# A change to a kernel

A Trainium2 kernel in raw Bass. Each change is traced through the code before it is run; then its result is given, and at the end why.

## The inputs

From the reference program:

~~~python
D_MODEL = 1024
BATCH = 1
SEQ = 512
DEPTH = 1
SSM_CH = 16
D_SSM = 512
SSM_GROUPS = D_SSM // SSM_CH
SSM_STATE = 64
N_HEADS = 8
HEAD_DIM = 64
D_ATTN = N_HEADS * HEAD_DIM
D_MIX = D_SSM + D_ATTN
IDX_HEADS = 8
IDX_DIM = 64
TOPK_MAX = 256
Q_BLOCK = 128
D_FF = 2816
CONV_W = 3
ROPE_THETA = 10000.0
EPS = 1e-6
D_IN_PROJ = D_SSM + 3 * D_ATTN + IDX_HEADS * IDX_DIM + IDX_DIM + IDX_HEADS
kernel_name = "hymba_s5_dsa_convffn_adaln"
~~~

The reference program's inputs, by name, type and shape:

~~~text
x: float32 [1, 512, 1024]
c: float32 [1, 1024]
positions: int32 [1, 512]
w_ada: float32 [1, 1024, 6144]
b_ada: float32 [1, 6144]
norm_mix: float32 [1, 1024]
w_in: float32 [1, 1024, 2632]
ssm_log_dt: float32 [1, 32]
ssm_a_re: float32 [1, 32, 64]
ssm_a_im: float32 [1, 32, 64]
ssm_b_re: float32 [1, 32, 64, 16]
ssm_b_im: float32 [1, 32, 64, 16]
ssm_c_re: float32 [1, 32, 16, 64]
ssm_c_im: float32 [1, 32, 16, 64]
ssm_d: float32 [1, 512]
ssm_w_glu: float32 [1, 512, 512]
ssm_b_glu: float32 [1, 512]
q_norm: float32 [1, 64]
k_norm: float32 [1, 64]
out_norm_ssm: float32 [1, 512]
out_norm_attn: float32 [1, 512]
w_out: float32 [1, 1024, 1024]
norm_ffn: float32 [1, 1024]
w_up: float32 [1, 1024, 5632]
conv_w: float32 [1, 3, 5632]
conv_b: float32 [1, 5632]
w_down: float32 [1, 2816, 1024]
~~~

## The kernel

This version passes the check below. Parts that the changes do not touch are left out, as marked.

~~~python
import math
from contextlib import ExitStack
import numpy as np
import concourse.bass as bass
from concourse import mybir
F32 = mybir.dt.float32
F32R = mybir.dt.float32r
I32 = mybir.dt.int32
ALU = mybir.AluOpType
ACT = mybir.ActivationFunctionType
AX = mybir.AxisListType.X
P = 128
SEQ, D_MODEL = 512, 1024
TT, KD = SEQ // P, D_MODEL // P
HEADS, HD = 8, 64
HALF = HD // 2
CH, GROUPS, STATE = 16, 32, 64
GP = GROUPS // 2
GH = GP // 2
NG = 2 * GH
CHUNK = 8
NCH = SEQ // CHUNK
# ... lines 23 to 50 left out
ADA_DVE = (8, 6)
X_BANKS = (6, 7, 4)
# ... lines 53 to 59 stand in the diff
S5_LAST_G = 21
GELU_AT = {17: 0, 20: 1}
ADA_STEPS = {21: 1, 22: 1, 23: 1, 24: 3, 25: 2, 26: 2, 27: 2}
# ... lines 63 to 72 stand in the diff
LO_DVE = U_GLU
def layer(nc, x, c, positions, w_ada, b_ada, norm_mix, w_in, ssm_log_dt, ssm_a_re, ssm_a_im, ssm_b_re,
          ssm_b_im, ssm_c_re, ssm_c_im, ssm_d, ssm_w_glu, ssm_b_glu, q_norm, k_norm, out_norm_ssm,
# ... lines 76 to 82 stand in the diff
        def sem(name):
            return ctx.enter_context(nc.semaphore(name))
        bank = [ctx.enter_context(nc.psum_tensor(f"bank{i}", [P, 512], F32)) for i in range(8)]
# ... lines 86 to 89 left out
        ident = sb("ident", [P, P])
# ... lines 91 to 97 left out
        wi = sb("wi", [P, TT, HEADS])
        stat = sb("stat", [P, 640])
        up32 = sb("up32", [P, 2, 512])
# ... lines 101 to 104 left out
        s5_mem = sb("s5_mem", [P, 8192])
        mixer = ExitStack()
        arena = sb("arena", [P, ARENA], stack=mixer)
        def cut(a, *shape):
            n = math.prod(shape)
            assert a + n <= ARENA
            v = arena[:, a:a + n]
            names = "abcd"[:len(shape)]
            if len(shape) == 1:
                return v
            return v.rearrange(f"p ({' '.join(names)}) -> p {' '.join(names)}",
                               **{k: s for k, s in zip(names, shape)})
# ... lines 117 to 125 left out
        bias = [cut(21160, P)] + score[1:]
        rope = cut(22440, 6, TT, HD)
# ... lines 128 to 134 stand in the diff
        ada_first_acc = cut(16384, 2, 2, 512)
        halves = [[cut(a, 2, D_MODEL) for a in (26024, 28072)],
                  [s5_mem[:, a:a + 2048].rearrange("p (k n) -> p k n", k=2) for a in (2048, 6144)],
                  [cut(a, 2, D_MODEL) for a in (0, 2048)], [cut(a, 2, D_MODEL) for a in (4096, 14336)]]
        ada_late = [halves[i] for i in (0, 1, 0, 0, 2, 3)]
        gate2_w = [cut(3072, 4, D_MODEL), cut(7168, 4, D_MODEL)]
        gate1_row, gate2_row = cut(13056, D_MODEL), cut(26024, D_MODEL)
# ... lines 142 to 155 stand in the diff
        turn_part = [cut(17408, 512), cut(17920, 512)]
        s5_p = cut(18688, 24, GP)
# ... lines 158 to 171 stand in the diff
        chunk_rows = xh[0:NCH, :, :].rearrange("c a n -> c (a n)")
        chunk_in = chunk_rows.rearrange("c (i n) -> c i n", i=CHUNK)
        group_in = xh[NCH:2 * NCH, :, :].rearrange("c a n -> c (a n)").rearrange("c (g m) -> c g m", g=GROUPS)
# ... lines 175 to 213 left out
        S = {n: sem(n) for n in (
# ... lines 215 to 222 left out
            "logit_ready", "prob_ready", "prob_turned", "prob_t_ready", "pv_done", "y_attn_ready", "u_loaded",
# ... lines 224 to 238 stand in the diff
        def unit_view(buf, n, *shape):
            k, m = shape
            return buf[:, slot(n), 0:k * m].rearrange("p (k m) -> p k m", k=k)
        def turned_state(E, link, half, part, spare):
            by_group = lambda v: v.rearrange("p (g c) -> p g c", g=GH)[:, :, 0:NCH - 1]
            gs = slice(GH * half, GH * (half + 1))
            a, b = (by_group(s5_t[half][:, r, :]) for r in range(2))
            e1, e2 = turn[:, 0, gs, 0:NCH - 1], turn[:, 1, gs, 0:NCH - 1]
            x, z = s5_x[half][:, part, :, 1:NCH], by_group(spare)
# ... lines 248 to 251 left out
        def source_of_v(E, link, half, part):
            gs = slice(GH * half, GH * (half + 1))
            vt, t1 = s5_vt[half], vt_part.rearrange("p (g j h) -> p g j h", g=GH, j=CHUNK)
# ... lines 255 to 263 left out
            else:
                link(E.tensor_tensor(t1, bi, pr, ALU.mult))
                E.tensor_tensor(vt[:, 1], vt[:, 1], t1, ALU.add).then_inc(S["vt_ready"], 1)
        block = ctx.enter_context(nc.Block())
        @block.sync
        def _(sp):
            def load(dst, src, s):
                sp.dma_start(dst, src).then_inc(S[s], 16)
            def unit(n, dst, src):
                if n >= 2:
                    sp.wait_ge(S["lo_ready"], n - 1)
                sp.dma_start(dst, src).then_inc(S[f"raw_loaded{slot(n)}"], 16)
# ... lines 276 to 290 left out
            for n0 in (U_QI, U_K, U_Q, U_U, U_V):
# ... lines 292 to 296 left out
                if n0 == U_QI:
                    sp.wait_ge(S["ada_acc_ready"], 1)
                    load(tail_raw, w_in_k[:, :, 2560:2560 + TAIL], "tail_raw")
                    for i, bsrc in enumerate((ssm_b_re, ssm_b_im)):
                        load(s5_b[:, i], bsrc[0].rearrange("(g q) p h -> (q p) g h", q=2), "s5_loaded")
                if n0 == U_K:
                    sp.wait_ge(S["x_t_ready"], KD)
                    for i, csrc in enumerate((ssm_c_re, ssm_c_im)):
                        for q in range(2):
                            load(c_rows[:, i, :, q, :], csrc[0].rearrange("(a g) h p -> (g h) a p", a=4), "c_rows_loaded")
                if n0 == U_V:
                    for t in range(TT):
                        sp.wait_ge(S["proj_read"], 12 + t + 1)
                        sp.dma_start(u_dram[t * P:(t + 1) * P, :], v_tok[:, t, :]).then_inc(S["u_stored"], 16)
            sp.wait_ge(S["c_t"], 1)
            sp.wait_ge(S["u_stored"], 16 * TT)
            load(chunk_rows, u_dram.rearrange("(c i) n -> c (i n)", i=CHUNK), "u_loaded")
            unit(U_GLU, unit_view(w_raw, U_GLU, 4, 512), ssm_w_glu[0].rearrange("(k p) n -> p k n", p=P))
            w_out_k = w_out[0].rearrange("(k p) n -> p k n", p=P)
            def out_unit(n):
# ... lines 317 to 333 stand in the diff
                load(y_ssm[:, :, ns], y_dram.rearrange("(a p) n -> p a n", p=P)[:, :, ns], f"y_loaded{half}")
            for half in range(2):
                for part in range(2):
                    sp.wait_ge(S[f"s5_state{half}{part}"], 1)
            sp.wait_ge(S["y_mm"], 2)
            later_ada(0, (0,))
            y_load(0)
            sp.wait_ge(S["y_mm"], 4)
# ... lines 342 to 344 left out
            load(gate1_row, b_ada[0, 2048:3072].partition_broadcast(P), "gate1_row")
            out_unit(1)
            sp.wait_ge(S["ada_used"], 1)
# ... lines 348 to 350 left out
            sp.wait_ge(S["ada_used"], 3)
            later_ada(3)
            out_unit(2)
            sp.wait_ge(S["y_attn_ready"], TT)
            later_ada(4)
            out_unit(3)
            sp.wait_ge(S["ada_used"], 4)
            later_ada(5)
            w_up_k = w_up[0].rearrange("(k p) (s n) -> p k s n", p=P, s=2)
            def up_units(j):
                for kh in range(2):
                    sp.wait_ge(S["lo_ready"], j * 2 + (U_UP + kh - 1))
# ... lines 363 to 367 left out
            sp.wait_ge(S["ada_used"], 6)
# ... lines 369 to 373 left out
            with sp.Fori(0, FT // 2 - 1, 2) as j:
                for i in range(2):
                    sp.wait_ge(S["lo_ready"], j + (U_DOWN + i - 1))
# ... lines 377 to 380 left out
            sp.wait_ge(S["lo_ready"], UNITS - 2)
# ... lines 382 to 386 left out
            for t in range(TT):
                for nb in range(2):
                    sp.wait_ge(S["sum_ready"], 2 * t + nb + 1)
                    sp.dma_start(out_rows[:, t, 512 * nb:512 * nb + 512], xh[:, t, 512 * nb:512 * nb + 512]
                                 ).then_inc(S["stored"], 16)
            sp.wait_ge(S["stored"], 16 * 2 * TT)
# ... lines 393 to 398 left out
        def _(pool):
            G = nc.gpsimd
            chain = [0]
            def link(ins):
                chain[0] += 1
                ins.then_inc(S["pool_chain"], 1)
                pool.wait_ge(S["pool_chain"], chain[0])
# ... lines 406 to 417 stand in the diff
            def future(t):
                pool.wait_ge(S["relu_used"], HEADS * t)
# ... lines 420 to 422 left out
            def weigh_lags(half):
                gs = slice(GH * half, GH * (half + 1))
                w = lag_w[half]
                t1 = up32[:].rearrange("p a n -> p (a n)").rearrange("p (g l h) -> p g l h", g=GH, l=CHUNK)
# ... lines 427 to 435 stand in the diff
                G.tensor_tensor(o_i, cr, ni, ALU.mult)
                link(G.tensor_tensor(t1, ci, pr, ALU.mult))
                G.tensor_tensor(o_i, o_i, t1, ALU.add).then_inc(S["lag_w_ready"], 1)
                pool.wait_ge(S["lag_w_ready"], half + 1)
            def turn_step(n):
                w1, w2, w3, w4, q1, q2 = (s5_p[:, i] for i in (20, 21, 22, 23, 4, 5))
                if n == 1:
                    pool.wait_ge(S["s5_params"], 1)
# ... lines 444 to 446 left out
                    G.tensor_copy(w3, s5_p[:, 17])
                    link(G.tensor_copy(w4, s5_p[:, 18]))
                t1, t2 = (v[:, 0:GP * n].rearrange("p (g c) -> p g c", g=GP) for v in turn_part)
                a_r, a_i = turn[:, 0, :, 0:n], turn[:, 1, :, 0:n]
                o_r, o_i = turn[:, 0, :, n:2 * n], turn[:, 1, :, n:2 * n]
                f_r, f_i = (v.unsqueeze(2).broadcast_to([P, GP, n]) for v in (w3, w4))
                G.tensor_tensor(o_r, a_r, f_r, ALU.mult)
                G.tensor_tensor(t1, a_i, f_i, ALU.mult)
                G.tensor_tensor(o_i, a_r, f_i, ALU.mult)
# ... lines 456 to 459 left out
                G.tensor_tensor(o_r, o_r, t1, ALU.subtract)
                ins = G.tensor_tensor(o_i, o_i, t2, ALU.add)
                if 2 * n == NCH:
                    ins.then_inc(S["turn_ready"], 1)
                    return
                G.tensor_tensor(w3, w1, w2, ALU.subtract)
# ... lines 466 to 472 stand in the diff
                    link(G.tensor_tensor(o_i, a_r, a_i, ALU.mult))
                    G.tensor_tensor(o_r, w1, w2, ALU.subtract)
                    link(G.tensor_tensor(o_i, o_i, o_i, ALU.add))
                lr, li = (vec_cols[:, a:a + GP] for a in (C_ARE, C_AIM))
                lb_r, lb_i, den, n1 = (s5_p[:, i] for i in (10, 11, 14, 15))
                pool.wait_ge(S["s5_sin"], 1)
                G.tensor_tensor(lb_r, mag, cos_t, ALU.mult)
                link(G.tensor_tensor(lb_i, mag, sin_t, ALU.mult))
# ... lines 481 to 484 left out
                link(G.tensor_tensor(n1, lb_r, ones[:, 0:GP], ALU.subtract))
# ... lines 486 to 493 left out
                for n in (1, 2, 4):
                    a_r, a_i = power[:, 0, 1:n + 1, :], power[:, 1, 1:n + 1, :]
                    b_r, b_i = (power[:, i, n, :].unsqueeze(1).broadcast_to([P, n, GP]) for i in range(2))
                    o_r, o_i = (power[:, i, n + 1:2 * n + 1, :] for i in range(2))
# ... lines 498 to 505 left out
                for j in range(CHUNK):
                    G.tensor_copy(power_back[:, :, j, :], power[:, :, CHUNK - 1 - j, :])
                pool.wait_ge(S["s5_loaded"], 32)
                pool.wait_ge(S["rot_ready"], 5)
                by_channel = lambda v: v.unsqueeze(2).broadcast_to([P, GP, CH])
                G.tensor_tensor(s5_bb[:, 0], s5_b[:, 0], by_channel(cf_r), ALU.mult)
                G.tensor_tensor(bb_part[0], s5_b[:, 1], by_channel(cf_i), ALU.mult)
                G.tensor_tensor(s5_bb[:, 1], s5_b[:, 0], by_channel(cf_i), ALU.mult)
                link(G.tensor_tensor(bb_part[1], s5_b[:, 1], by_channel(cf_r), ALU.mult))
                G.tensor_tensor(s5_bb[:, 0], s5_bb[:, 0], bb_part[0], ALU.subtract)
                G.tensor_tensor(s5_bb[:, 1], s5_bb[:, 1], bb_part[1], ALU.add).then_inc(S["s5_bb_ready"], 1)
                square(ur, ui, cos_t, sin_t)
                square(w3, w4, ur, ui)
                square(ur, ui, w3, w4)
                link(G.tensor_tensor(r8, mag, mag, ALU.mult))
                link(G.tensor_tensor(r8, r8, r8, ALU.mult))
# ... lines 522 to 542 stand in the diff
            turn_step(32)
            future(3)
            pool.wait_ge(S["turn_ready"], 1)
            pool.wait_ge(S["vt_ready"], 1)
            for part in range(3):
                source_of_v(G, link, 1, part)
            pool.wait_ge(S["rot_ready"], 9)
# ... lines 550 to 555 stand in the diff
            pool.wait_ge(S["s5_state10"], 1)
            pool.wait_ge(S["s5_state11"], 1)
# ... lines 558 to 571 left out
        def _(act):
            chain = [0]
            def link(ins):
                chain[0] += 1
                ins.then_inc(S["act_chain"], 1)
                act.wait_ge(S["act_chain"], chain[0])
# ... lines 578 to 583 left out
            def load(dst, src, s):
                act.dma_start(dst, src).then_inc(S[s], 16)
            rows = lambda v, n: v.rearrange("(a p) -> a p", a=n)
# ... lines 587 to 592 left out
            load(vec_rows[64:68, 0, :], rows(out_norm_ssm[0], 4), "rows_loaded")
            load(vec_rows[68:72, 0, :], rows(out_norm_attn[0], 4), "rows_loaded")
            load(vec_rows[0:88, 1, :], conv_w[0, 0:2, :].rearrange("j (a p) -> (j a) p", p=P), "rows_loaded")
            load(vec_rows[0:44, 2, :], rows(conv_w[0, 2, :], 44), "rows_loaded")
            load(vec_rows[44:88, 2, :], rows(conv_b[0], 44), "rows_loaded")
# ... lines 598 to 606 left out
            nc.scalar.activation(vec_cols[:], bank[4][:, 0:296], ACT.Copy).then_inc(S["vec_cols_ready"], 1)
            act.wait_ge(S["rstd_x_ready"], 1)
# ... lines 609 to 621 stand in the diff
                    act.dma_start(pos_i, positions[0].rearrange("(a p) -> p a", p=P), allow_slow_non_contiguous=True
                                  ).then_inc(S["pos_loaded"], 16)
                    load(inv_bc, inv_freq[0].partition_broadcast(P), "bc_loaded")
# ... lines 625 to 633 stand in the diff
                if k >= 2:
                    act.wait_ge(S["act_in_ready"], k - 1)
                nc.scalar.activation(up32[:, k % 2, :], bank[X_BANKS[k % 3]][:], ACT.Identity, scale=scale1[:, k:k + 1],
# ... lines 637 to 667 left out
            nc.scalar.activation(s5_p[:, 8:10], s5_p[:, 6:8], ACT.Sin).then_inc(S["s5_sin"], 1)
# ... lines 669 to 674 left out
            for r in range(2):
                for q in range(2):
                    hp = slice(64 * q, 64 * q + 64)
# ... lines 678 to 736 left out
            for t in range(2):
                act.wait_ge(S["v_mm"], t + 1)
# ... lines 739 to 742 left out
            for i in range(2):
                gs = slice(NG * i, NG * (i + 1))
                nc.scalar.activation(
                    group_in[:, gs, :].rearrange("c g (i h) -> c g i h", i=CHUNK),
                    chunk_in.rearrange("c i (g h) -> c g i h", g=GROUPS)[:, gs], ACT.Copy).then_inc(S["u_grouped"], 1)
            def s5(stage, half, part):
# ... lines 749 to 753 left out
                if stage == "glu":
# ... lines 755 to 758 left out
                    nc.scalar.activation(up32[:, t % 2, :], bank[6 + t % 2][:], ACT.Tanh, scale=0.5).then_inc(S["tanh_z"], 1)
                    return
                if stage == "values":
                    t = half
                    act.wait_ge(*((S["v_mm"], 3) if t == 2 else (S["weights_used"], U_V + 2)))
                    nc.scalar.activation(v_tok[:, t, :], bank[4 + t][:], ACT.Copy).then_inc(S["proj_read"], 1)
                    return
                for b in range(2):
                    i = 2 * part + b
                    src = bank[6 + b]
                    if stage == "V":
                        act.wait_ge(S["v_t"], 4 * half + i + 1)
                        nc.scalar.activation(s5_v[half][:, 2 * i:2 * i + 2],
                                             src[:].rearrange("p (g r n) -> p g r n", g=2, r=2), ACT.Copy
# ... lines 773 to 786 stand in the diff
                        g = GH * half + 4 * i
                        for q in range(2):
                            ins = nc.scalar.activation(
                                chunk_in.rearrange("c i (g q h) -> c q g i h", q=2, h=CH)[:, q, g:g + 4],
                                src[NCH * q:NCH * (q + 1), :].rearrange("c (g i h) -> c g i h", g=4, i=CHUNK), ACT.Copy)
                        ins.then_inc(S["y_read"], 1)
                if stage == "y":
                    ns = slice(256 * half, 256 * half + 256)
                    act.wait_ge(S["y_read"], 2 * half + 2)
                    act.dma_start(y_dram.rearrange("(c i) n -> c i n", i=CHUNK)[:, :, ns], chunk_in[:, :, ns]
                                  ).then_inc(S[f"y_stored{half}"], 16)
            def turned_probs(i):
                t = i // HEADS
# ... lines 800 to 826 left out
            for i in range(ATT_UNITS):
# ... lines 828 to 833 left out
                if i in GELU_AT:
                    half = GELU_AT[i]
                    ns = slice(256 * half, 256 * half + 256)
                    act.wait_ge(S[f"y_loaded{half}"], 16)
# ... lines 838 to 846 stand in the diff
            turned_probs(ATT_UNITS - 1)
# ... lines 848 to 897 left out
            def up_out(j):
# ... lines 899 to 914 left out
                for q in range(2):
                    act.wait_ge(S["ff32_ready"], j * 2 + (q + 1))
                    nc.scalar.activation(ff_hi[:, bass.ds(j * 2 + q, 1), :].rearrange("p a t -> p (a t)"),
                                         up32[:, q, :], ACT.Copy).then_inc(S["ff_hi_ready"], 1)
# ... lines 919 to 924 left out
        def _(dve):
            V = nc.vector
            count = {}
            def link(ins, s="dve_chain"):
                count[s] = count.get(s, 0) + 1
                ins.then_inc(S[s], 1)
                dve.wait_ge(S[s], count[s])
# ... lines 932 to 934 left out
            def signal(ins, s):
                count[s] = count.get(s, 0) + 1
                ins.then_inc(S[s], 1)
# ... lines 938 to 973 left out
            V.tensor_copy(vec_rows[32:32 + GP, 3, :].rearrange("g (q p) -> g q p", q=2),
                          dt_rows[32:32 + GP, :].unsqueeze(2).broadcast_to([GP, 2, 64])).then_inc(S["dt_spread"], 1)
            def ada(half, ks):
                for k in ks:
                    if k % 4 == 0:
                        dve.wait_ge(S[f"ada_first_loaded{2 * half + k // 4}"], 32)
                    dst, src = ada_first_acc[:, half], ada_first[:, half, k]
# ... lines 981 to 993 left out
            def late_ada(n, steps=range(4)):
                acc = ada_late_acc[n // 2]
                for k in steps:
                    src = ada_late[n][k // 2][:, k % 2, :] if n < 6 else gate2_w[n - 6][:, k, :]
# ... lines 998 to 1021 left out
            def split(k, s, ready):
                n = k
# ... lines 1024 to 1030 stand in the diff
            sin_t, cos_t = s5_p[:, 8], s5_p[:, 9]
            lb_r, lb_i, cf_r, cf_i, den, n1, n2, ur, ui, r8, w1, w2, w3, w4 = (s5_p[:, i] for i in range(10, 24))
            for k in range(KD):
# ... lines 1034 to 1036 left out
                elif k == 3:
# ... lines 1038 to 1042 left out
                    for i in range(2):
                        link(V.tensor_tensor(ang[:, :, HALF * i:HALF * (i + 1)], pos_f.unsqueeze(2).broadcast_to([P, TT, HALF]),
                                             inv_bc.unsqueeze(1).broadcast_to([P, TT, HALF]), ALU.mult))
# ... lines 1046 to 1115 left out
            def top_k(rounds, ending):
                for tiles in rounds:
                    dve.wait_ge(S["future_set"], tiles[-1])
                    after = [marked(V.max(top8[t % 2], score[t])) for t in tiles]
                    for n, t in enumerate(tiles):
                        dve.wait_ge(S["dve_chain"], after[n])
                        after[n] = marked(V.match_replace(score[t], top8[t % 2], score[t], TAKEN))
                    dve.wait_ge(S["dve_chain"], after[-1])
                for t in ending:
                    link(V.tensor_scalar(bias[t], score[t], TAKEN, MASK, ALU.not_equal, ALU.mult))
# ... lines 1126 to 1161 left out
            dve.wait_ge(S["s5_bb_ready"], 1)
            for part in range(3):
                source_of_v(V, link, 0, part)
            def logits(i):
                t = i // HEADS
# ... lines 1167 to 1169 left out
                signal(V.tensor_tensor_reduce(out=logit[:, i % LOGITS, 0:KEYS[t]], in0=bank[i % 2][:, 0:KEYS[t]], in1=bias[t],
                                              scale=q_scale[:, i:i + 1], scalar=3.0e38, op0=ALU.add, op1=ALU.min,
                                              accum_out=neg_max[:, i:i + 1]), "logit_ready")
            def heads_out(t):
                dve.wait_ge(S["pv_done"], HEADS * (t + 1))
                w = slice(HEADS * t, HEADS * (t + 1))
                link(V.reciprocal(rinv[:, w], psum_p[:, w]))
# ... lines 1177 to 1188 stand in the diff
                er, ei = flat(turn[:, 0, gs]), flat(turn[:, 1, gs])
                zr, zi = s5_z
                t1, t2 = s5_t[half][:, 0, :], s5_t[half][:, 1, :]
                if part == 0:
                    dve.wait_ge(S["turn_ready"], 1)
                    dve.wait_ge(S["state_mm"], half + 1)
# ... lines 1195 to 1200 left out
                    link(V.tensor_tensor(t2, sr, ei, ALU.mult), "state_read")
# ... lines 1202 to 1209 left out
                    link(V.tensor_tensor_scan(t2, fr, zi, 0.0, ALU.mult, ALU.add), "scanned")
# ... lines 1211 to 1217 left out
            def gated(t):
                dve.wait_ge(S["tanh_z"], t + 1)
                signal(V.scalar_tensor_tensor(y_ssm[:, t, :], up32[:, t % 2, :], 1.0, y_ssm[:, t, :], ALU.add, ALU.mult),
                       "glu_read")
            def mix_lo(k, b):
                dve.wait_ge(S["mix_t_read"], k + 1)
                signal(V.scalar_tensor_tensor(act_lo[:, k, :], bank[b][:], vec_cols[:, C_NSSM + k:C_NSSM + k + 1],
                                              act_hi[:, k, :].bitcast(F32), ALU.mult, ALU.subtract), "mix_in")
            def norm_y(w, y, scale):
# ... lines 1227 to 1230 left out
                    link(V.tensor_scalar(rstd_y[:, ws], rstd_y[:, ws], scale, None, ALU.mult))
# ... lines 1232 to 1237 stand in the diff
                logits(i + 1)
                for j in (i, i + 1):
# ... lines 1240 to 1242 left out
                    top_k(*top_k_rounds(j))
                    if j in (HEADS + 2, 2 * HEADS + 2, 3 * HEADS + 2):
# ... lines 1245 to 1253 stand in the diff
                            g_lo(0)
                            g_lo(1)
                        elif stage == "glu" and back == 2:
                            gated(half)
                    for _ in range(ADA_STEPS.get(j, 0)):
# ... lines 1259 to 1271 left out
            dve.wait_ge(S["gate1_sum"], 1)
            dve.wait_ge(S["gate1_row"], 16)
            for nb in range(2):
                ns = slice(512 * nb, 512 * nb + 512)
                link(V.tensor_tensor(gate1_row[:, ns], bank[4 + nb][:], gate1_row[:, ns], ALU.add), "gate1_read")
# ... lines 1277 to 1361 left out
            dve.wait_ge(S["gate2_row"], 16)
# ... lines 1363 to 1377 left out
        def _(pe):
            T = nc.tensor
# ... lines 1380 to 1507 left out
            def score_pair(pair):
# ... lines 1509 to 1521 left out
                T.matmul(a, qi_lo[up, g, ts], ki_hi[up, ks], start=False, stop=True).then_inc(S["score_mm"], 1)
                T.matmul(b, qi_lo[down, g, ts], ki_hi[down, ks], start=False, stop=True).then_inc(S["score_mm"], 1)
# ... lines 1524 to 1550 left out
            for t in range(2):
                values_product(bank[6 + t][:], t, 1).then_inc(S["v_mm"], 1)
                turn_head(t + 1, "rot_ready", 5, rot_q)
            turn_head(3, "rot_ready", 5, rot_q)
            def logits(i):
                t, h = i // HEADS, i % HEADS
                hp = slice(64 * (h % 2), 64 * (h % 2) + 64)
# ... lines 1558 to 1580 left out
            def s5(stage, half, part):
# ... lines 1582 to 1608 left out
                if stage == "values":
                    t = half
                    pe.wait_ge(S["proj_read"], 16 + t - 1)
                    for kh in range(2):
# ... lines 1613 to 1615 left out
                        elif kh:
                            ins.then_inc(S["v_mm"], 1)
                    return
                if stage == "V":
                    if part:
                        pe.wait_ge(S["v_ready"], b0 + 2)
                    else:
                        pe.wait_ge(S["vt_ready"], half + 1)
                        if half:
                            pe.wait_ge(S["v_ready"], 4)
                        else:
                            pe.wait_ge(S["proj_read"], 20)
                    for g in range(4 * part, 4 * part + 4):
                        for r in range(2):
                            ins = flip(bank[6 + g % 4 // 2][:, ((g % 2) * 2 + r) * P:((g % 2) * 2 + r + 1) * P],
                                       s5_vt[half][:, r, g].rearrange("p j h -> p (j h)"))
                        if g % 2:
# ... lines 1633 to 1650 stand in the diff
                            ins = T.matmul(bank[6 + r][hp, (g // 2) * NCH:(g // 2 + 1) * NCH],
# ... lines 1652 to 1671 stand in the diff
                        pe.wait_ge(S["y_read"], 2)
                    else:
                        pe.wait_ge(S["state_read"], 2)
# ... lines 1675 to 1687 stand in the diff
            pe.wait_ge(S["proj_read"], 16)
# ... lines 1689 to 1694 left out
            def keep_busy(i):
                T.matmul(bank[2 + i % 2][:], ident[:], k_t[:, 0, :], start=True, stop=True)
# ... lines 1697 to 1741 left out
            ins.then_inc(S["gate1_sum"], 1)
# ... lines 1743 to 1756 left out
            pe.wait_ge(S["gate1_read"], 2)
# ... lines 1758 to 1891 left out
~~~

## The check

Each version is built for the chip and then run in the instruction-level simulator with its race detector on. The run must end, and the outputs must be finite and agree with the reference within bounds. A version can fail by a data race, a semaphore race, a deadlock, NaN or inf, wrong values, a read of memory that it has not written, or a refusal by the build. The simulator fills memory that was never written with NaN and refuses most reads of bytes that still belong to an earlier tile. The race detector takes semaphore waits and drains, with what follows from them, as order. Queue order serves between TensorE's matmuls and transposes, except in the row-tile case below; on another engine it does not order a compute instruction's write after an earlier compute instruction's read, whatever the distance. It also counts as data races, when nothing orders them, two engines on one PSUM bank and 32-partition quadrant, reads included; two matmuls from different row tiles of one tiling mode into one bank and quadrant; and two Pool instructions in which different Q7 cores both read or both write the same 16 partitions, the cores being counted from each operand's start partition. A wait on an engine's compute instruction covers its earlier compute instructions. Most reads of SBUF or PSUM bytes last written under another tensor's name are refused, padding included.

## Change 1, to the kernel above

~~~diff
--- before.py
+++ after.py
@@ -53,7 +53,7 @@
 COLS = {U_U: 0, U_Q: 512, U_K: 1024, U_V: 1536, U_QI: 2048}
 ATT_UNITS = TT * HEADS
 S5_AT = {0: ("values", 2, 0), 1: ("values", 3, 0), 2: ("V", 0, 0), 3: ("V", 0, 1), 4: ("V", 1, 0), 5: ("V", 1, 1),
-         6: ("u", 0, 0), 7: ("lags", 0, 0), 10: ("lags", 1, 0), 11: ("states", 0, 0), 12: ("u", 1, 0), 13: ("states", 1, 0),
+         6: ("lags", 0, 0), 7: ("u", 0, 0), 8: ("u", 1, 0), 9: ("states", 0, 0), 11: ("states", 1, 0),
          14: ("y", 0, 0), 15: ("y", 1, 0), 18: ("g", 0, 0), 20: ("g", 1, 0),
          21: ("glu", 0, 0), 22: ("glu", 1, 0), 23: ("glu", 2, 0), 24: ("glu", 3, 0)}
 LAST_Y = 15
@@ -63,10 +63,12 @@
 GATE2_AT = {1: (0, 1, 2), 2: (0,), 3: (0, 1, 2), 4: (0,)}
 GATE2_SUM = 8
 SQUARE_AT = {20: (0,), 22: (1,), 24: (4,), 25: (5,), 26: (6,), 27: (7,), 28: (2,)}
-ROUNDS = {**{i: 2 for i in range(8)}, **{i: 4 for i in range(8, 12)}, 16: 3, 17: 3, 18: 2, 19: 1, 20: 2, 21: 2, 22: 2, 23: 1}
+AHEAD = (1, 1, 1)
+ROUNDS = {**{i: (1, 1) for i in (0, 1, 2, 4, 5)}, 3: (1, 1, 2, 2, 2), 6: (1, 2), 7: (2, 2),
+          8: (2, 2, 2), 9: (2, 2), 10: (2, 2, 2), 11: (2, 2),
+          **{i: (3, 3) for i in range(13, 18)}, **{i: (3,) for i in range(18, 24)}}
 def top_k_rounds(i):
-    t = i // HEADS + 1
-    return ((t,),) * ROUNDS.get(i, 0), ((t,) if i < 24 and i % HEADS == 7 else ())
+    return [(t,) for t in ROUNDS.get(i, ())], ((i // HEADS + 1,) if i < 24 and i % HEADS == 7 else ())
 KEEP_BUSY = (*range(8, 24, 2), 28, 30)
 OUT_BANK = ((0, 1, 2, 3), (4, 5, 6, 7))
 LOGITS = 3
@@ -76,7 +78,6 @@
           out_norm_attn, w_out, norm_ffn, w_up, conv_w, conv_b, w_down, inv_freq, out):
     u_dram = nc.dram_tensor("u_dram", (SEQ, 512), F32, kind="Internal").ap()
     y_dram = nc.dram_tensor("y_dram", (SEQ, 512), F32, kind="Internal").ap()
-    lag_dram = nc.dram_tensor("lag_dram", (CH, GROUPS, 2 * CHUNK - 1, CH), F32, kind="Internal").ap()
     with ExitStack() as ctx:
         def sb(name, shape, dt=F32, stack=ctx):
             return stack.enter_context(nc.sbuf_tensor(name, shape, dt))
@@ -128,7 +129,7 @@
         vec_rows = cut(18432, 4, P)
         tail_t = cut(17408, 512)[0:TAIL]
         ki_w = cut(19616, TT, TAIL)
-        d_eye = cut(25000, GP, CH)[0:2 * CH]
+        d_eye = cut(25000, 2, GH, 2, CH)[P - 2 * CH:P]
         b_glu_row = cut(25512, 512)[0:1]
         square_at = [up32[:].rearrange("p a n -> p (a n)"), cut(18944, D_MODEL)]
         ada_first = cut(0, 2, KD, 2, 512)
@@ -142,14 +143,14 @@
         ada_late_acc = [cut(a, D_MODEL) for a in (12032, 21288, 22440, 25000)]
         logit = cut(10240, LOGITS, 512)
         prob, prob_t = cut(14336, 2, 512), cut(15360, 2, 512)
-        lag_w = [cut(16384, 2, GH, CHUNK + 1, CH), cut(12032, 2, GH, CHUNK + 1, CH)]
+        lag_w = [cut(a, 2, GH, CHUNK, CH) for a in (16384, 12032)]
         turn = cut(8192, 2, GP, NCH)
         s5_b, s5_c = cut(21288, 2, GP, CH), cut(21800, 2, GP, CH)
         power = cut(19072, 2, CHUNK + 1, GP)
         power_neg = cut(22312, CHUNK, GP)
         power_back = cut(19360, 2, CHUNK, GP)
         s5_bb = cut(22440, 2, GP, CH)
-        bb_part = [cut(18432, GP, CH), cut(25256, GP, CH)]
+        bb_part = [cut(18432, GP, CH), cut(23976, GP, CH)]
         vt_part = up32[:].rearrange("p a n -> p (a n)")
         pre_q = cut(26024, TT, 512)
         squared = cut(28072, TT, 512)
@@ -158,14 +159,13 @@
         scan_r = cut(23464, GH, NCH)
         s5_v = [s5_mem[:, a:a + 2048].rearrange("p (g r n) -> p g r n", g=GH, r=2) for a in (0, 2048)]
         s5_vt = [cut(a, 2, GH, CHUNK, CH) for a in (26024, 28072)]
-        s5_m = [cut(a, NG, P) for a in (26024, 28072)]
-        s5_u = [v.rearrange("p (g n) -> p g n", g=NG) for v in (s5_mem[:, 4096:5120], up32[:].rearrange("p a n -> p (a n)"))]
+        s5_m = [cut(a, CHUNK, NG, CH) for a in (26024, 28072)]
+        s5_u = [v.rearrange("p (g n) -> p g n", g=NG) for v in (s5_mem[:, 4096:5120], cut(23976, 1024))]
         s5_z = [cut(21288, 512), cut(22952, 512)]
-        lags = [cut(a, GH, CHUNK, CH)[0:2 * CH] for a in (26024, 28072)]
+        lags = cut(22440, 2, GH, 2, CH)
         c_rows = xh[:, 0:2, :].rearrange("p t n -> p (t n)")[:, 0:1024].rearrange(
             "p (r a q n) -> p r a q n", r=2, a=4, q=2)
         s5_x = [s5_mem[:, a:a + 1024].rearrange("p (r g c) -> p r g c", r=2, g=GH) for a in (5120, 6144)]
-        bb_diag = cut(23976, 2, GP, 2 * CH)
         state_part = cut(7680, 512)
         s5_t = [cut(6656, 2, 512), s5_mem[:, 7168:8192].rearrange("p (r n) -> p r n", r=2)]
         square_to = [cut(a, 512) for a in (18688, 19200)]
@@ -224,15 +224,15 @@
             "u_grouped", "s5_loaded", "c_rows_loaded", "lag_w_ready", "turn_ready", "ada_sums_read",
             "gate2_ready", "bb_ready", "index_hi_ready", "rstd_h_ready", "mod2_ready", "hn_t", "hn_even",
             "hn_read", "c_t", "c_t_read", "s5_angle",
-            "s5_sin", "scanned", "s5_params", "vt_ready", "v_t", "v_ready", "lag_mm", "lags_ready", "lags_stored",
-            "zeros_stored", "m_loaded", "zero_ready", "lag_d_added", "u_t", "u_t_read", "state_mm",
+            "s5_sin", "scanned", "s5_params", "vt_ready", "v_t", "v_ready", "lag_mm", "lags_ready",
+            "m_loaded0", "m_loaded1", "m_zero", "u_t", "u_t_read", "state_mm",
             "state_read", "s5_state00", "s5_state01", "s5_state10", "s5_state11", "y_mm", "y_read", "y_stored0", "y_stored1", "y_loaded0", "y_loaded1", "gelu_ready", "g_t",
             "g_t_read", "glu_in", "glu_mm", "tanh_z", "glu_read", "ss_y_ready", "yn_ready", "mix_t",
             "mix_t_read", "mix_in", "out_mm", "h_ready", "ss_h_ready", "hn_ready", "mlp_in", "up_mm",
             "tap_ready", "conv_read", "conv_ready", "gelu_up", "ff32_ready", "ff_hi_ready", "ff_lo_ready",
             "down_mm", "sum_ready", "stored", "dve_chain", "act_chain", "pool_chain",
             "d_loaded", "x_again", "b_rows_loaded", "vec_cols_ready", "tail_raw", "tail_hi", "tail_lo", "tail_mm",
-            "gate1_sum", "gate1_read", "bb_zero", "x_zero", "s5_bb_ready", "v_mm", "gate1_row", "gate2_row",
+            "gate1_sum", "gate1_read", "x_zero", "s5_bb_ready", "v_mm", "gate1_row", "gate2_row",
         )}
         def slot(n):
             return (n + 1) % 2
@@ -317,17 +317,12 @@
                 unit(U_OUT + n, unit_view(w_raw, U_OUT + n, 4, 512),
                      w_out_k[:, 4 * (n % 2):4 * (n % 2) + 4, 512 * (n // 2):512 * (n // 2) + 512])
             out_unit(0)
-            sp.wait_ge(S["zeros_stored"], 32)
+            sp.wait_ge(S["lags_ready"], 2)
+            sp.wait_ge(S["m_zero"], 2)
             for half in range(2):
-                sp.wait_ge(S["lag_d_added"], 2 * half + 2)
-                gs = slice(NG * half, NG * (half + 1))
-                for q in range(2):
-                    sp.dma_start(lag_dram[:, gs].rearrange("c (g q) l h -> c q g l h", q=2)[:, q, :, CHUNK - 1:, :],
-                                 lags[half][CH * q:CH * q + CH]).then_inc(S["lags_stored"], 16)
-                sp.wait_ge(S["lags_stored"], 32 * (half + 1))
-                for j in range(CHUNK):
-                    load(s5_m[half][CH * j:CH * (j + 1)].rearrange("p g (l h) -> p g l h", l=CHUNK),
-                         lag_dram[:, gs, CHUNK - 1 - j:2 * CHUNK - 1 - j, :], "m_loaded")
+                for i in range(CHUNK):
+                    n = CH * (i + 1)
+                    load(s5_m[half][0:n, i], lags[P - n:P, half].rearrange("p g q h -> p (g q) h"), f"m_loaded{half}")
             def y_load(half):
                 ns = slice(256 * half, 256 * half + 256)
                 sp.wait_ge(S[f"y_stored{half}"], 16)
@@ -406,12 +401,10 @@
             def lo(slot, width=UNIT):
                 nc.gpsimd.tensor_tensor(w_lo[:, slot, 0:width], w_raw[:, slot, 0:width],
                                         w_hi[:, slot, 0:width].bitcast(F32), ALU.subtract).then_inc(S["lo_ready"], 1)
-            nc.gpsimd.memset(s5_mem[:, 0:2048], 0.0).then_inc(S["zero_ready"], 1)
             link(nc.gpsimd.memset(ident[:], 0.0))
             nc.gpsimd.affine_select(out=ident[:], in_=ident[:], compare_op=ALU.not_equal, fill=1.0, base=0,
                                     pattern=[[-1, P]], channel_multiplier=1).then_inc(S["ident_ready"], 1)
             nc.gpsimd.memset(ones[:], 1.0).then_inc(S["ones_ready"], 1)
-            nc.gpsimd.memset(bb_diag, 0.0).then_inc(S["bb_zero"], 1)
             link(nc.gpsimd.memset(bias[0], 0.0))
             link(nc.gpsimd.affine_select(out=bias[0], in_=bias[0], compare_op=ALU.is_ge, fill=MASK, base=0,
                                          pattern=[[-1, P]], channel_multiplier=1))
@@ -427,9 +420,7 @@
                 spread = lambda v: v.rearrange("p l g -> p g l").unsqueeze(3).broadcast_to([P, GH, CHUNK, CH])
                 cr, ci = (s5_c[:, i, gs].unsqueeze(2).broadcast_to([P, GH, CHUNK, CH]) for i in range(2))
                 pr, pi, ni = (spread(v[:, :, gs]) for v in (power[:, 0, 1:, :], power[:, 1, 1:, :], power_neg))
-                o_r, o_i = w[:, 0, :, 1:, :], w[:, 1, :, 1:, :]
-                G.tensor_copy(w[:, 0, :, 0, :], s5_c[:, 0, gs])
-                G.tensor_copy(w[:, 1, :, 0, :], s5_c[:, 1, gs])
+                o_r, o_i = w[:, 0], w[:, 1]
                 G.tensor_tensor(o_r, cr, pr, ALU.mult)
                 link(G.tensor_tensor(t1, ci, pi, ALU.mult))
                 link(G.tensor_tensor(o_r, o_r, t1, ALU.add))
@@ -466,7 +457,7 @@
                 link(G.tensor_tensor(w4, q1, q1, ALU.add))
             def s5_rest():
                 cf_r, cf_i, ur, ui, r8, w1, w2, w3, w4 = (s5_p[:, i] for i in (12, 13, 17, 18, 19, 20, 21, 22, 23))
-                mag, sin_t, cos_t, mask = s5_p[:, 1], s5_p[:, 8], s5_p[:, 9], s5_p[0:2 * CH, 2]
+                mag, sin_t, cos_t = s5_p[:, 1], s5_p[:, 8], s5_p[:, 9]
                 def square(o_r, o_i, a_r, a_i):
                     G.tensor_tensor(w1, a_r, a_r, ALU.mult)
                     G.tensor_tensor(w2, a_i, a_i, ALU.mult)
@@ -522,21 +513,17 @@
                 G.tensor_tensor(power_neg, power[:, 1, 1:, :], power[:, 1, 1:, :], ALU.subtract)
                 link(G.tensor_tensor(r8, r8, r8, ALU.mult))
                 G.tensor_tensor(power_neg, power_neg, power[:, 1, 1:, :], ALU.subtract).then_inc(S["s5_params"], 1)
-            def s5_diagonals():
-                mask = s5_p[0:2 * CH, 2]
-                pool.wait_ge(S["d_loaded"], 32)
-                pool.wait_ge(S["s5_bb_ready"], 1)
-                link(G.tensor_tensor(mask, ident[0:2 * CH, 0:CH], ident[0:2 * CH, CH:2 * CH], ALU.add))
-                for q in range(2):
-                    hp = slice(64 * q, 64 * q + 64)
-                    link(G.tensor_copy(bb_diag[hp, :, :, CH * q:CH * q + CH], s5_bb[hp]))
-                G.tensor_tensor(d_eye, d_eye, mask.unsqueeze(1).broadcast_to([2 * CH, GP, CH]), ALU.mult
+            def skip_diagonals():
+                pool.wait_ge(S["d_loaded"], 16)
+                d_rows = d_eye.rearrange("p b g q h -> p (b g q) h")
+                mask = ident[P - 2 * CH:P, P - CH:P]
+                G.tensor_tensor(d_rows, d_rows, mask.unsqueeze(1).broadcast_to([2 * CH, GROUPS, CH]), ALU.mult
                                 ).then_inc(S["bb_ready"], 1)
                 pool.wait_ge(S["bb_ready"], 1)
             s5_rest()
             for n in (1, 2, 4, 8):
                 turn_step(n)
-            s5_diagonals()
+            skip_diagonals()
             future(1)
             turn_step(16)
             future(2)
@@ -550,6 +537,9 @@
             pool.wait_ge(S["turned_ready"], 13)
             pool.wait_ge(S["vt_ready"], 2)
             weigh_lags(0)
+            pool.wait_ge(S["lag_mm"], 1)
+            for half in range(2):
+                G.memset(s5_m[half][:, 0:CHUNK - 1].rearrange("p i g h -> p (i g h)"), 0.0).then_inc(S["m_zero"], 1)
             weigh_lags(1)
             pool.wait_ge(S["scanned"], 1)
             turned_state(G, link, 0, 1, state_part)
@@ -609,13 +599,7 @@
             for t in range(TT):
                 nc.scalar.activation(xh[:, t, :], xh[:, t, :], ACT.Copy, scale=rstd_x[:, t:t + 1]
                                      ).then_inc(S["xn_ready"], 1)
-            act.wait_ge(S["zero_ready"], 1)
-            for i in range(2):
-                act.dma_start(lag_dram[:, NG * i:NG * (i + 1), 0:CHUNK - 1, :],
-                              s5_mem[0:CH, 0:NG * (CHUNK - 1) * CH].rearrange("p (g l h) -> p g l h", g=NG, l=CHUNK - 1)
-                              ).then_inc(S["zeros_stored"], 16)
             hi(U_QI)
-            act.wait_ge(S["zeros_stored"], 32)
             for k in range(KD):
                 if k == 4:
                     hi(U_QI + 1)
@@ -625,9 +609,7 @@
                     load(gq_bc, q_norm[0].partition_broadcast(P), "bc_loaded")
                     load(gk_bc, k_norm[0].partition_broadcast(P), "bc_loaded")
                     load(b_glu_row, ssm_b_glu, "b_rows_loaded")
-                    for q in range(2):
-                        load(d_eye[CH * q:CH * q + CH],
-                             ssm_d[0].rearrange("(g q h) -> q g h", q=2, h=CH)[q].partition_broadcast(CH), "d_loaded")
+                    load(d_eye.rearrange("p b g q h -> p (b g q h)"), ssm_d[0].partition_broadcast(2 * CH), "d_loaded")
                 if k % 4 == 0:
                     act.wait_ge(S["mod1_ready"], k // 4 + 1)
                 act.wait_ge(S["x_t_ready"], k + 1)
@@ -773,14 +755,11 @@
                                              ).then_inc(S["v_ready"], 1)
                     elif stage == "u":
                         act.wait_ge(S["u_t"], 2 * half + i + 1)
-                        if half and i == 0:
-                            act.wait_ge(S["lag_w_ready"], 2)
                         nc.scalar.activation(s5_u[half][:, 8 * i:8 * i + 8], src[:].rearrange("p (g n) -> p g n", g=8),
                                              ACT.Copy).then_inc(S["u_t_read"], 1)
                     elif stage == "lags":
-                        act.wait_ge(S["lag_mm"], 2 * half + i + 1)
-                        nc.scalar.activation(lags[half][:, 4 * i:4 * i + 4],
-                                             src[0:2 * CH, :].rearrange("p (g l h) -> p g l h", g=4, l=CHUNK),
+                        act.wait_ge(S["lag_mm"], 1)
+                        nc.scalar.activation(lags[:, :, :, i, :], src[:, 0:256].rearrange("p (b g h) -> p b g h", b=2, g=GH),
                                              ACT.Copy).then_inc(S["lags_ready"], 1)
                     elif stage == "y":
                         act.wait_ge(S["y_mm"], 2 * half + i + 1)
@@ -838,9 +817,9 @@
                     nc.scalar.activation(y_ssm[:, :, ns], y_ssm[:, :, ns], ACT.Gelu_apprx_tanh).then_inc(S["gelu_ready"], 1)
                 if i in S5_AT:
                     s5(*S5_AT[i])
-                if i == 3:
+                if i == 9:
                     hi(U_GLU)
-                if i == 5:
+                if i == 13:
                     hi(U_OUT)
                 for n in SQUARE_AT.get(i, ()):
                     square_y(n)
@@ -1024,7 +1003,6 @@
                 dve.wait_ge(S[s], n + 1)
                 signal(V.tensor_tensor(act_lo[:, k, :], up32[:, n % 2, :], act_hi[:, k, :].bitcast(F32), ALU.subtract),
                        ready)
-            dve.wait_ge(S["zeros_stored"], 32)
             lr, li, ldt = (vec_cols[:, a:a + GP] for a in (C_ARE, C_AIM, C_LDT))
             dt_, mag, th, cth, kk, k1, tc, ts, snt, cst = (s5_p[:, i] for i in range(10))
             ang_s, ang_c = s5_p[:, 6], s5_p[:, 7]
@@ -1177,12 +1155,6 @@
                 signal(V.tensor_tensor(y_attn[:, t, :].rearrange("p (h d) -> p h d", h=HEADS),
                                        bank[4 + t % 2][:].rearrange("p (h d) -> p h d", h=HEADS),
                                        rinv[:, w].unsqueeze(2).broadcast_to([P, HEADS, HD]), ALU.mult), "y_attn_ready")
-            def add_d(half):
-                for i in range(2):
-                    dve.wait_ge(S["lags_ready"], 2 * half + i + 1)
-                    g = 4 * i
-                    signal(V.tensor_tensor(lags[half][:, g:g + 4, 0, :], lags[half][:, g:g + 4, 0, :],
-                                           d_eye[:, GH * half + g:GH * half + g + 4, :], ALU.add), "lag_d_added")
             def scan(half, part):
                 gs = slice(GH * half, GH * (half + 1))
                 flat = lambda v: v.rearrange("p g c -> p (g c)")
@@ -1232,6 +1204,7 @@
                 for t in range(TT):
                     signal(V.tensor_scalar(y[:, t, :], y[:, t, :], rstd_y[:, 4 * w + t:4 * w + t + 1], None, ALU.mult),
                            "yn_ready")
+            top_k([(t,) for t in AHEAD], ())
             ada_at = [0]
             for i in range(0, ATT_UNITS, 2):
                 logits(i)
@@ -1245,9 +1218,7 @@
                         heads_out(i // HEADS - 1)
                     for back in (1, 2):
                         stage, half, part = S5_AT.get(j - back, ("none", 0, 0))
-                        if stage == "lags" and back == 1:
-                            add_d(half)
-                        elif stage == "states" and back == 1:
+                        if stage == "states" and back == 1:
                             for step in range(3):
                                 scan(half, step)
                         elif stage == "g" and back == 1 and half == 0:
@@ -1633,18 +1604,16 @@
                             ins.then_inc(S["v_t"], 1)
                 elif stage == "u":
                     pe.wait_ge(S["u_grouped"], 2)
-                    pe.wait_ge(S["v_ready"], 8)
-                    if half:
-                        pe.wait_ge(S["state_read"], 1)
+                    pe.wait_ge(*((S["lags_ready"], 2), (S["u_t_read"], 2))[half])
                     for g in range(NG):
                         ins = flip(bank[6 + g // 8][:, (g % 8) * NCH:(g % 8 + 1) * NCH], group_in[:, NG * half + g, :],
                                    NCH, NCH)
                         if g % 8 == 7:
                             ins.then_inc(S["u_t"], 1)
                 elif stage == "states":
-                    pe.wait_ge(S["u_t_read"], 2 * half + 2)
-                    if half == 0:
-                        pe.wait_ge(S["lags_ready"], 4)
+                    pe.wait_ge(S["u_t_read"], 4)
+                    if half:
+                        pe.wait_ge(S["state_read"], 1)
                     for g in range(NG):
                         hp = slice(64 * (g % 2), 64 * (g % 2) + 64)
                         for r in range(2):
@@ -1652,20 +1621,23 @@
                                            s5_v[half][:, g // 2, r, hp], s5_u[half][:, g, :], start=True, stop=True)
                     ins.then_inc(S["state_mm"], 1)
                 elif stage == "lags":
+                    pe.wait_ge(S["bb_ready"], 1)
+                    pe.wait_ge(S["v_ready"], 8)
+                    rows = slice(P - 2 * CH, P)
+                    for q in range(2):
+                        T.matmul(bank[6 + q][:, 0:256].rearrange("p (b g h) -> p b g h", b=2, g=GH), ident[rows, :],
+                                 d_eye[:, :, :, q, :], start=True, stop=False)
+                    for g in range(GP):
+                        for r in range(2):
+                            for q in range(2):
+                                hp = slice(64 * q, 64 * q + 64)
+                                ins = T.matmul(bank[6 + q][:, CH * g:CH * g + CH],
+                                               s5_vt[g // GH][hp, r, g % GH].rearrange("p j h -> p (j h)"),
+                                               s5_c[hp, r, g, :], start=False, stop=(g == GP - 1 and r == 1))
+                    ins.then_inc(S["lag_mm"], 1)
+                else:
                     pe.wait_ge(S["lag_w_ready"], half + 1)
-                    pe.wait_ge(S["bb_ready"], 1)
-                    pe.wait_ge(*((S["u_t_read"], 2), (S["lags_ready"], 2))[half])
-                    for g in range(GH):
-                        for r in range(2):
-                            ins = T.matmul(bank[6 + g // 4][0:2 * CH, (g % 4) * P:(g % 4 + 1) * P],
-                                           bb_diag[:, r, GH * half + g, :],
-                                           lag_w[half][:, r, g, 0:CHUNK, :].rearrange("p l h -> p (l h)"),
-                                           start=(r == 0), stop=(r == 1))
-                        if g % 4 == 3:
-                            ins.then_inc(S["lag_mm"], 1)
-                else:
-                    pe.wait_ge(S["lags_ready"], 2 * half + 2)
-                    pe.wait_ge(S["m_loaded"], 16 * CHUNK * (half + 1))
+                    pe.wait_ge(S[f"m_loaded{half}"], 16 * CHUNK)
                     for r in range(2):
                         pe.wait_ge(S[f"s5_state{half}{r}"], 1)
                     if half:
@@ -1675,13 +1647,13 @@
                     for g in range(GH):
                         o = bank[6 + g // 4][:, (g % 4) * P:(g % 4 + 1) * P]
                         for q in range(2):
-                            T.matmul(o[NCH * q:NCH * (q + 1)], s5_u[half][:, 2 * g + q, :], s5_m[half][:, 2 * g + q, :],
-                                     start=True, stop=False)
+                            T.matmul(o[NCH * q:NCH * (q + 1)].rearrange("c (i h) -> c i h", i=CHUNK),
+                                     s5_u[half][:, 2 * g + q, :], s5_m[half][:, :, 2 * g + q, :], start=True, stop=False)
                         for r in range(2):
                             for q in range(2):
                                 hp = slice(64 * q, 64 * q + 64)
                                 ins = T.matmul(o[hp], s5_x[half][hp, r, g, :],
-                                               lag_w[half][hp, r, g, 1:, :].rearrange("p l h -> p (l h)"),
+                                               lag_w[half][hp, r, g].rearrange("p l h -> p (l h)"),
                                                start=False, stop=(r == 1))
                         if g % 4 == 3:
                             ins.then_inc(S["y_mm"], 1)
~~~

### Trace

1. The diff, hunk by hunk.
- `S5_AT`: one `lags` stage at 6, `u` at 7 and 8, `states` at 9 and 11.
- `AHEAD` and `ROUNDS`: top-k rounds become tuples of tiles.
- `lag_dram` goes.
- `d_eye`: 25000..25512, partitions 96..127.
- `lag_w`: 2048 words each. `bb_part[1]`: 23976..24232.
- `s5_m`: reordered to (i, group, h). `s5_u[1]`: 23976..25000. `lags`: 22440..22952. `bb_diag` goes.
- Semaphores: `m_loaded0`, `m_loaded1` and `m_zero` are new; `m_loaded`, `zero_ready`, `zeros_stored`, `lags_stored`, `lag_d_added`, `bb_zero` go.
- SP: sixteen shifted loads from `lags`.
- Pool: two early memsets go, `skip_diagonals` is new, two `s5_m` memsets are added.
- ACT: the zero stores go, the `d_eye` load changes, the `lags` copy changes, `hi` moves to 9 and 13.
- DVE: a wait and `add_d` go; `AHEAD` rounds come before the loop.
- PE: `lags`, `u`, `states` and `y` are rewritten.

2. Do the top-k counts still hold? The old table gives tile 1 8×2 = 16 rounds, tile 2 4×4 = 16, tile 3 3+3+2+1+2+2+2+1 = 16. New tile 1: 3 ahead, 10 from steps 0, 1, 2, 4, 5, 2 from step 3, 1 from step 6, which is 16. Tile 2: 3+1+2+3+2+3+2 = 16, done at 11. Tile 3: 5×2+6 = 16, done at 23. The endings at 7, 15 and 23 follow the last round of their tile, and `logits(8)` comes after j = 7.

3. Can the early rounds deadlock? `AHEAD` waits `future_set` 1. Pool reaches `future(1)` after `s5_rest`, four `turn_step`s and `skip_diagonals`, whose visible waits (`rot_ready` 5, `s5_loaded`, `d_loaded`) come from earlier work; DVE has already waited for `s5_bb_ready`. Tile 2 at j = 3 waits `future_set` 2, and Pool has only `turn_step(16)` in between. Consecutive rounds on one tile wait through `dve.wait_ge(S["dve_chain"], after[-1])`.

4. Is the lag algebra right? `power_back` puts power 7−j at index j, so a row 16b+h of V has lag 7−b. `s5_m[half][0:n, i]` takes `lags[P - n:P, half]`, so row block j comes from block 7−i+j, of lag i−j. For i = 0, n = 16: rows 112..127, lag 0. For i = 3, n = 64: j = 0 takes block 4, lag 3. For i = 7, all 128 rows. The rest stays zero from the memset, as causality asks. The old lag-0 term multiplied `s5_bb` by `s5_c` for both r, added; the new product adds `s5_vt[r]` times `s5_c[r]`, with the sign held in `s5_c` as before.

5. Is D placed on lag 0 only? `mask = ident[96:128, 112:128]` is zero on rows 96..111 and an identity on 112..127. The stationary `ident[rows, :]` sends row 96+k to output partition 96+k. `d_eye[:, :, :, q, :]` has shape [32, 2, 8, 16], its free dims equal to those of the output view. The flat D order (b g q h) is group 16b+2g+q, which `s5_m`'s group index 2g+q uses within a half.

6. PSUM in `lags`: the first matmul has K = 32 at row 96, the others K = 64. Bank 6 gets only row tile 0 of the 64 mode and bank 7 only row tile 64, so no two row tiles of one mode meet in a bank. Start 96 is a legal row tile by the Trainium skill's TensorE page. Each bank has one `start=True`, writing columns 0..255 in all four quadrants; per the skill's PSUM page the later `start=False` writes add on those columns, and column 16g agrees with (b g h).

7. Bank hand-over, 6 and 7: V to lags by `v_ready` 8; lags to u0 by `lags_ready` 2; u0 to u1 by `u_t_read` 2; u1 to states0 by `u_t_read` 4; states0 to states1 by `state_read` 1; then y0 by `state_read` 2. All these waits stand in the code. u0's 64-row flips at partition 64 follow the lag products only after ACT's copies, so their row tiles are ordered too.

8. Does `states` at 11 stall? It needs DVE's scan at j = 10, which follows DVE `logits(10)` and `logits(11)`. Formerly PE step 12 needed j = 12, behind `logits(13)`, so PE runs logits further ahead than is now needed. y0 at 14 needs the scan at j = 12, behind `logits(13)`.

9. `s5_m` lies over `s5_vt`. The Pool memset waits `lag_mm` 1, which follows the last PE reads of V. It skips i = 7, which is loaded over all 128 rows. SP waits `lags_ready` 2 and `m_zero` 2 before any load, and y waits all 128 increments of its own half's semaphore, 8×16. No unwritten byte is read. Pool's wait cannot cycle: `lag_mm` needs `v_ready` 8 and `bb_ready`, both earlier than the memset.

10. `lags` lies over `s5_bb`. Its last readers are the two `source_of_v`, each closed by `vt_ready`; PE's V stage waits for them, and ACT's copy follows PE. Its later neighbour `s5_z[1]` starts at 22952. `ada_late_acc[2]` starts at 22440, but the late steps come after y, which waited for the loads from `lags`.

11. `s5_u[1]` lies where `bb_diag` was kept from the beginning through step 10, and where Pool's `bb_part[1]` now sits briefly. Pool's use precedes `s5_bb_ready`, hence `vt_ready`, hence u1. It ends at 25000, where `d_eye` starts. `up32` is thus released, which is why ACT's `lag_w_ready` 2 wait can go; `weigh_lags` still writes `up32` after `vt_ready` 2. Part of the `cut` list is left out, so other users of 24232..25000 between steps 10 and 15, or of 25256..25512 before the `d_eye` load, cannot be excluded.

12. `skip_diagonals` on Pool starts both operands at 96 while `ident` was written from 0, so the cores differ. The preceding `turn_step(8)` ends with a `link` wait that covers earlier Pool work, and `bb_ready` is awaited after it.

13. Removed waits: `zeros_stored` guarded the reads of the zeroed `s5_mem` and the zeros stored in `lag_dram`; the memset, those stores and `lag_dram` go together. DVE also lost an edge from ACT; its `s5_p` work reads `vec_cols`, and the wait for that is in lines left out.

14. `hi(U_GLU)` at 9 and `hi(U_OUT)` at 13: `out_unit(0)` needs only the units below U_GLU, so SP is not held up. Where the `lo` of U_GLU is taken is left out; the visible Pool sequence up to the `s5_state11` wait has none, which suits the later place.

15. Weighing: no fault follows from the printed lines. The riskiest access is the zeroing and partial loading of `s5_m` over `s5_vt`, closed by `pool.wait_ge(S["lag_mm"], 1)` and `sp.wait_ge(S["m_zero"], 2)`. The remaining risk is in lines left out, a race over a reused arena range first. The forecast is a pass.

Verdict before the run: it passes the check (chance of passing: 77 in 100).

### Result

The version passed the check. It also gave the right result on a Trainium2 chip.

## Why change 1 passed

A near version failed with a data race:

~~~text
RaceCondition: Serialization hazard (Pool instruction with Q7 core 0 reading SBUF partitions 96-111 then Pool instruction with Q7 core 6 reading SBUF partitions 96-111): the earlier instruction is Pool instruction #126 and engine Pool is only synchronized with Pool instructions through #125 when the current instruction issues; two Q7 cores both reading, or both writing, the same 16 SBUF partitions at the same time can corrupt data and hang the Pool engine (seen on trn2 hardware). Make the Pool engine wait for the earlier instruction's completion before it issues the current one.
Earlier instruction:
[cut]
~~~

From that version to this one:

~~~diff
--- before.py
+++ after.py
@@ -226,5 +226,5 @@
             "hn_read", "c_t", "c_t_read", "s5_angle",
             "s5_sin", "scanned", "s5_params", "vt_ready", "v_t", "v_ready", "lag_mm", "lags_ready",
-            "m_loaded", "m_zero", "u_t", "u_t_read", "state_mm",
+            "m_loaded0", "m_loaded1", "m_zero", "u_t", "u_t_read", "state_mm",
             "state_read", "s5_state00", "s5_state01", "s5_state10", "s5_state11", "y_mm", "y_read", "y_stored0", "y_stored1", "y_loaded0", "y_loaded1", "gelu_ready", "g_t",
             "g_t_read", "glu_in", "glu_mm", "tanh_z", "glu_read", "ss_y_ready", "yn_ready", "mix_t",
@@ -323,5 +323,5 @@
                 for i in range(CHUNK):
                     n = CH * (i + 1)
-                    load(s5_m[half][0:n, i], lags[P - n:P, half].rearrange("p g q h -> p (g q) h"), "m_loaded")
+                    load(s5_m[half][0:n, i], lags[P - n:P, half].rearrange("p g q h -> p (g q) h"), f"m_loaded{half}")
             def y_load(half):
                 ns = slice(256 * half, 256 * half + 256)
@@ -520,4 +520,5 @@
                 G.tensor_tensor(d_rows, d_rows, mask.unsqueeze(1).broadcast_to([2 * CH, GROUPS, CH]), ALU.mult
                                 ).then_inc(S["bb_ready"], 1)
+                pool.wait_ge(S["bb_ready"], 1)
             s5_rest()
             for n in (1, 2, 4, 8):
@@ -1637,5 +1638,5 @@
                 else:
                     pe.wait_ge(S["lag_w_ready"], half + 1)
-                    pe.wait_ge(S["m_loaded"], 16 * CHUNK * (half + 1))
+                    pe.wait_ge(S[f"m_loaded{half}"], 16 * CHUNK)
                     for r in range(2):
                         pe.wait_ge(S[f"s5_state{half}{r}"], 1)
~~~

The place most likely to break is the multiply in `skip_diagonals`. Its operands start at partition 96: `d_eye` is cut to `[P - 2 * CH:P]` and `mask` is `ident[P - 2 * CH:P, P - CH:P]`. Q7 cores are counted from the operand's start, so cores 0 and 1 read partitions 96-111 and 112-127. A Pool instruction starting at partition 0 reads 96-111 with core 6.

What keeps it right is `pool.wait_ge(S["bb_ready"], 1)` straight after the multiply. The near version lacked that line, and its message has core 0 and then core 6 reading 96-111, with Pool synchronised only through #125. The message cuts the pair off, but #126 is likely this multiply and the later one likely the next Pool instruction, from `future(1)`, of which only the `relu_used` wait is printed. The repair also gives each half its own `m_loaded` semaphore; the message does not concern that.

On the other side, `turn_step(8)` ends in a `link`, which already waits for the Pool work before.

The rule that two cores must not both read, or both write, the same 16 partitions unsynchronised comes from the check and the message. The kernel before the change had the wait too; its final multiply started at partition 0, and its copies at `hp` each went through `link`.

The trace in hindsight. Step 12 decided it: it saw that "the cores differ" and named the wait on each side, though not the likely clash with `future(1)`, and step 15 ranked the `s5_m` overlay as riskier.

Step 3 is false in "whose visible waits (`rot_ready` 5, `s5_loaded`, `d_loaded`)": the printed lines of those functions also wait on `s5_sin` 1, `s5_params` 1 and `bb_ready` 1. It also passes over `relu_used`, for which `future(1)` waits at 8 and `future(2)` at 16, so `turn_step(16)` is not all that stands before `future_set` 2. The conclusion stands.

The other counts hold on recount: 16 rounds per tile, 16 shifted loads, 8×16 = 128 per half.

Steps 11, 13 and 14 rested on left-out lines: arena users, the lost DVE edge, the `lo` of U_GLU. The pass settles these doubts for the simulator; the chip run shows only a right result.

To carry over. When a change moves a Pool operand to a non-zero start partition, recount its Q7 cores and check that a wait separates it from the Pool instructions before and after it that touch the same 16 partitions, two reads included.
